# A change to a kernel

A Trainium2 kernel in raw Bass. Each change is traced through the code before it is run; then its result is given, and at the end why.

## The inputs

From the reference program:

~~~python
D_MODEL = 2048
BATCH = 1
SEQ = 256
DEPTH = 1
HEAD_DIM = 128
MIX_WIDTH = D_MODEL
N_HEADS_DIFF = MIX_WIDTH // (2 * HEAD_DIM)
N_HEADS_DIL = MIX_WIDTH // (2 * HEAD_DIM)
DIFF_QK_DIM = HEAD_DIM // 2
DIFF_WIDTH = N_HEADS_DIFF * HEAD_DIM
DIL_WIDTH = N_HEADS_DIL * HEAD_DIM
IN_COLS = 3 * DIFF_WIDTH + 3 * DIL_WIDTH
D_FF = 4 * D_MODEL
DILATION_CONFIGS = ((128, 1), (512, 4), (2048, 16))
BLOCK = 128
ROPE_THETA = 10000.0
LN_EPS = 1e-5
SUBLN_EPS = 1e-5
NEG = -1e30
DEEPNORM_ALPHA = (2.0 * DEPTH) ** 0.25
DEEPNORM_BETA = (8.0 * DEPTH) ** -0.25
kernel_name = "hymba_diffattn_dilated_sqrelu_deepnorm"
_drawn_inputs = setup_inputs
def setup_inputs(seed: int = 0) -> dict:
    key = jax.random.key(seed)
    ks = jax.random.split(key, 16)
    f32 = jnp.float32
    x = jax.random.normal(ks[0], (BATCH, SEQ, D_MODEL), f32)
    w_in = jax.random.normal(ks[1], (DEPTH, D_MODEL, IN_COLS), f32) * D_MODEL ** -0.5
    col_scale = jnp.concatenate([
        jnp.ones((2 * DIFF_WIDTH,), f32), jnp.full((DIFF_WIDTH,), DEEPNORM_BETA, f32),
        jnp.ones((2 * DIL_WIDTH,), f32), jnp.full((DIL_WIDTH,), DEEPNORM_BETA, f32)])
    w_in = w_in * col_scale
    lambda_q1 = 0.1 * jax.random.normal(ks[2], (DEPTH, DIFF_QK_DIM), f32)
    lambda_k1 = 0.1 * jax.random.normal(ks[3], (DEPTH, DIFF_QK_DIM), f32)
    lambda_q2 = 0.1 * jax.random.normal(ks[4], (DEPTH, DIFF_QK_DIM), f32)
    lambda_k2 = 0.1 * jax.random.normal(ks[5], (DEPTH, DIFF_QK_DIM), f32)
    subln_g = 1.0 + 0.02 * jax.random.normal(ks[6], (DEPTH, HEAD_DIM), f32)
    w_out = jax.random.normal(ks[7], (DEPTH, MIX_WIDTH, D_MODEL), f32) * (MIX_WIDTH ** -0.5 * DEEPNORM_BETA)
    ln1_g = 1.0 + 0.02 * jax.random.normal(ks[8], (DEPTH, D_MODEL), f32)
    ln1_b = 0.02 * jax.random.normal(ks[9], (DEPTH, D_MODEL), f32)
    w_ff1 = jax.random.normal(ks[10], (DEPTH, D_MODEL, D_FF), f32) * (D_MODEL ** -0.5 * DEEPNORM_BETA)
    w_ff2 = jax.random.normal(ks[11], (DEPTH, D_FF, D_MODEL), f32) * (D_FF ** -0.5 * DEEPNORM_BETA)
    ln2_g = 1.0 + 0.02 * jax.random.normal(ks[12], (DEPTH, D_MODEL), f32)
    ln2_b = 0.02 * jax.random.normal(ks[13], (DEPTH, D_MODEL), f32)
    return {"x": x, "w_in": w_in, "lambda_q1": lambda_q1, "lambda_k1": lambda_k1,
            "lambda_q2": lambda_q2, "lambda_k2": lambda_k2, "subln_g": subln_g,
            "w_out": w_out, "ln1_g": ln1_g, "ln1_b": ln1_b, "w_ff1": w_ff1,
            "w_ff2": w_ff2, "ln2_g": ln2_g, "ln2_b": ln2_b}
def setup_inputs(seed=0):
    import zlib
    import numpy as np
    out = dict(_drawn_inputs(seed))
    spreads = {}
    factors = {'lambda_k2': 6.302,
     'subln_g': 22.287,
     'ln1_g': 7.801,
     'ln1_b': 7.542,
     'ln2_g': 8.483,
     'ln2_b': 8.076}
    for name, (base, spread) in spreads.items():
        noise = np.random.default_rng([zlib.crc32(name.encode()), seed]).standard_normal(out[name].shape)
        drawn = base * np.exp(spread * noise) if base else spread * noise
        out[name] = __import__('jax').numpy.asarray(drawn.astype(out[name].dtype))
    for name, factor in factors.items():
        out[name] = (out[name] * factor).astype(out[name].dtype)
    return out
~~~

## The kernel

This version passes the check below. Parts that the changes do not touch are left out, as marked.

~~~python
import concourse.bass as bass
import numpy as np
from concourse import mybir
P = 128
F32 = mybir.dt.float32
F32R = mybir.dt.float32r
ALU = mybir.AluOpType
ACT = mybir.ActivationFunctionType
AX = mybir.AxisListType
SEQ, D_MODEL, D_FF, HEAD_DIM = 256, 2048, 8192, 128
TT = SEQ // P
HEADS = D_MODEL // HEAD_DIM
# ... lines 13 to 16 left out
NC = 512
CHUNKS = D_MODEL // NC
CHUNKS_FF = D_FF // NC
# ... lines 20 to 23 left out
PER_GROUP = HEADS // GROUPS
# ... lines 25 to 27 left out
TPC = NC // P
# ... lines 29 to 43 left out
IN_PLAN = []
for group in range(GROUPS):
    pairs = [(which, group, half) for half in range(2) for which in range(2)]
    IN_PLAN += [(2, group, 0)] + sorted(pairs) if group == 0 else pairs + [(2, group, 0)]
IN_UNITS = [(c, k) for c, (which, group, half) in enumerate(IN_PLAN)
            for k in range(UPH if which == 2 else KT // KQ)]
# ... lines 50 to 53 left out
             for i in range(len(IN_PLAN))]
ROPE_CHUNK = [i for i, (which, group, half) in enumerate(IN_PLAN) if which < 2]
VALUE_CHUNK = [i for i, (which, group, half) in enumerate(IN_PLAN) if which == 2]
ROPE_AFTER = [CHUNK_END[i] + (2 if i == 2 else 0) for i in ROPE_CHUNK]
# ... lines 58 to 74 stand in the diff
        order += [(t, True), u]
    order += [t for t in plain if t not in order]
    return [t if isinstance(t, tuple) else (t, False) for t in order]
PASSES = [(part, half) for part in range(2) for half in range(2)]
PAIRS = [(p, t) for p, (part, half) in enumerate(PASSES) for t, fast in pass_order(part, half)]
FAST = [fast for part, half in PASSES for t, fast in pass_order(part, half)]
PASS_START = [min(q for q, (of, t) in enumerate(PAIRS) if of == p) for p in range(len(PASSES))]
PASS_END = [max(q for q, (of, t) in enumerate(PAIRS) if of == p) + 1 for p in range(len(PASSES))]
NTH = [FAST[:q].count(FAST[q]) for q in range(len(PAIRS))]
FAST_END = [FAST[:end].count(True) for end in PASS_END]
PLAIN_END = [end - fast for end, fast in zip(PASS_END, FAST_END)]
PART_END = PASS_END[1]
# ... lines 87 to 100 left out
ALPHA = 2.0 ** 0.25
# ... lines 102 to 111 left out
def constant_table():
    table = np.zeros((P, T_COLS), np.float32)
    table[:, T_ID:T_ID + P] = np.eye(P, dtype=np.float32)
    for at, dim in ((T_ROPE_A, HALF_DIM), (T_ROPE_B, HEAD_DIM)):
# ... lines 116 to 123 left out
    count = np.zeros((SEQ, SEQ))
    for window, dilation in DILATION_CONFIGS:
        count += causal & ((t - u) % dilation == 0) & (t - u <= window)
    for at, added in ((T_MASK_A, np.where(causal, 0.0, NEG)),
                      (T_MASK_B, np.where(count > 0, np.log(np.maximum(count, 1)), NEG))):
# ... lines 129 to 131 left out
def keys_of(tt):
    return slice(0, P) if tt == 0 else slice(P, KEYS)
def hybrid_layer(nc, x, x_turned, w_in, lq1, lk1, lq2, lk2, subln_g, w_out, ln1_g, ln1_b, w_ff1, w_ff2,
                 ln2_g, ln2_b, table, out):
    base = -(-nc.sbuf_base // 64) * 64
    KB = 1024
    def at(name, shape, dtype, offset):
        return nc.alloc_sbuf_tensor_at(name, shape, dtype, offset=base + offset)
    w_raw = at("w_raw", [P, SLOTS, KU * NC], F32, 0)
# ... lines 141 to 152 stand in the diff
    hid = at("hid", [P, 97 * KB // 4], F32R, H0)
    zeros = at("zeros", [P, P], F32, H0)
    ln2_gb = at("ln2_gb", [P, 2, D_MODEL], F32, H0)
    mixT_hi = at("mixT_hi", [P, HEADS, SEQ], F32R, H0)
    mixT_lo = at("mixT_lo", [P, HEADS, SEQ], F32R, H0 + 16 * KB)
    xT = at("xT", [P, KT, 2, SEQ], F32R, H0 + 32 * KB)
    xT_hi, xT_lo = xT[:, :, 0, :], xT[:, :, 1, :]
    ln1_gb = at("ln1_gb", [P, 2, D_MODEL], F32, H0 + 64 * KB)
    side_hi = at("side_hi", [P, SLOTS, KU * NC], F32R, H0 + 32 * KB)
    side_lo = at("side_lo", [P, SLOTS, KU * NC], F32R, H0 + 48 * KB)
    side_raw = at("side_raw", [P, SLOTS, KU * NC], F32, H0 + 80 * KB)
    A0 = H0 + 80 * KB
# ... lines 165 to 169 left out
    qT = at("qT", [P, 2, PER_GROUP, SEQ], F32, X0)
    kT = at("kT", [P, 2, PER_GROUP, SEQ], F32, X0 + 8 * KB)
    v_sb = [at(f"v_sb{n}", [P, TT, NC], F32, X0 + 16 * KB + n * 8 * KB) for n in range(2)]
    probs = at("probs", [P, 2, KEYS], F32, X0 + 20 * KB)
# ... lines 174 to 187 stand in the diff
    final_probs = at("final_probs", [P, KEYS], F32, 48 * KB)
    probsT = at("probsT", [P, KEYS], F32, 48 * KB + 1536)
    o_sb = at("o_sb", [P, TT, P], F32, 48 * KB + 3072)
    squares = at("squares", [P, TT, P], F32, A0 + 22 * KB)
    def part(first, n):
        return small[:, first:first + n]
    neg_max, row_sum = part(0, 4), part(4, 4)
    inv_sums = [part(8, 4), part(100, 4), part(104, 4)]
    diff_scale, sum_sq, o_scale = part(12, 2), part(14, 2), part(16, 2)
    mean_sq, root = part(18, 2), part(20, 2)
# ... lines 198 to 208 left out
    low_ps, high_ps = bank("low_ps", 0, 2 * TT), bank("high_ps", 4, 2 * TT)
# ... lines 210 to 215 left out
    def sem(name):
        sems[name] = nc.alloc_semaphore(name)
        return sems[name]
    w_loaded = [sem(f"w_loaded{s}") for s in range(SLOTS)]
    side_loaded = [sem(f"side_loaded{s}") for s in range(SLOTS)]
    side_rounded, side_split = sem("side_rounded"), sem("side_split")
    half_loaded = [sem(f"half_loaded{k}") for k in range(HALVED)]
    half_rounded, half_split = sem("half_rounded"), sem("half_split")
    w_rounded, w_split, w_used = sem("w_rounded"), sem("w_split"), sem("w_used")
    ident_loaded, tables_loaded = sem("ident_loaded"), sem("tables_loaded")
    x_loaded = [sem(f"x_loaded{k}") for k in range(UPH)]
    lam_loaded, gb1_loaded, gb2_loaded = sem("lam_loaded"), sem("gb1_loaded"), sem("gb2_loaded")
    lam_mult, lam_summed, lam_exped, lam_ready = (
        sem("lam_mult"), sem("lam_summed"), sem("lam_exped"), sem("lam_ready"))
    powers_ready, zeroed = sem("powers_ready"), sem("zeroed")
    y1_loaded, x_rounded, x_split = sem("y1_loaded"), sem("x_rounded"), sem("x_split")
    turned, turn_rounded, turn_split = sem("turned"), sem("turn_rounded"), sem("turn_split")
    proj_done, v_copied = sem("proj_done"), sem("v_copied")
    rope_terms, roped = sem("rope_terms"), sem("roped")
    low_copied, qk_summed, rotated = sem("low_copied"), sem("qk_summed"), sem("rotated")
    scores_done, masked, max_found = sem("scores_done"), sem("masked"), sem("max_found")
    exp_done, sum_inverted = sem("exp_done"), sem("sum_inverted")
    diff_scaled, combined = sem("diff_scaled"), sem("combined")
    probs_turned, probsT_copied = sem("probs_turned"), sem("probsT_copied")
    pv_done, squared = sem("pv_done"), sem("squared")
    mean_ready, root_ready, scale_ready = sem("mean_ready"), sem("root_ready"), sem("scale_ready")
    o_ready, o_turned = sem("o_ready"), sem("o_turned")
    mix_rounded, mix_split = sem("mix_rounded"), sem("mix_split")
    out_done, y1_summed, y1_stats = sem("out_done"), sem("y1_summed"), sem("y1_stats")
    moments, var_ready, std_ready = sem("moments"), sem("var_ready"), sem("std_ready")
    centred, x1_ready = sem("centred"), sem("x1_ready")
    ff1_done, relu_done, hid_squared = sem("ff1_done"), sem("relu_done"), sem("hid_squared")
    hid_copied, hid_summed = sem("hid_copied"), sem("hid_summed")
    hid_turned, hid_rounded, hid_split = sem("hid_turned"), sem("hid_rounded"), sem("hid_split")
    hid_powered, hid_formed = sem("hid_powered"), sem("hid_formed")
    pair_loaded = [sem(f"pair_loaded{s}") for s in range(4)]
    plain_rounded, plain_split, plain_used = sem("plain_rounded"), sem("plain_split"), sem("plain_used")
# ... lines 253 to 258 stand in the diff
    x_d = x.rearrange("b (t p) d -> p (b t) d", p=P)
    out_d = out.rearrange("b (t p) d -> p (b t) d", p=P)
    def by_unit(w):
        return w.rearrange("l (u k p) (c n) -> p (l u) k c n", k=KU, p=P, n=NC)
    w_qk_d = w_in.rearrange("l (u k p) (c n) -> p (l u) k c n", k=KQ, p=P, n=2 * P)
    w_in_d, w_out_d, w_ff1_d = by_unit(w_in), by_unit(w_out), by_unit(w_ff1)
    w_ff2_d = w_ff2.rearrange("l (t p) (h n) -> p (l t) h n", p=P, n=HALF)
# ... lines 266 to 271 left out
    def hid_block(c, b, low):
        first = (HID_AT[c] + (BLOCKS[c] if low else 0) + b) * P
        return hid[:, first:first + P]
    def hid_part(c, low):
        first = (HID_AT[c] + (BLOCKS[c] if low else 0)) * P
# ... lines 277 to 292 left out
    def in_chunk(i):
        g, part = i // 3, i % 3
        return 6 * (g // 2) + 2 * part + g % 2
    def load_chunk_unit(sp, w, u, row, chunk, slot, back=SLOTS):
        if u >= SLOTS:
            sp.wait_ge(w_split, u - (back - 1))
# ... lines 299 to 311 left out
    def load_in_unit(sp, u):
        c, k = IN_UNITS[u]
        which, group, half = IN_PLAN[c]
# ... lines 315 to 321 left out
    def sync_program(sp):
# ... lines 323 to 328 left out
        for u in range(OPENING, U_OUT):
            load_in_unit(sp, u)
            if u in X_AT:
                cols = slice(X_AT.index(u) * KU * P, (X_AT.index(u) + 1) * KU * P)
                sp.wait_ge(x_split, UPH)
                sp.dma_start(y1[:, :, cols], x_d[:, :, cols]).then_inc(y1_loaded, 16)
# ... lines 335 to 356 left out
        for q in range(PART_END, LAST):
            if q != PART_END + 2:
                load_pair(sp, q)
            for n, v in enumerate((ln2_g, ln2_b)):
                if q == PASS_START[3] + 6 + 3 * n:
                    sp.wait_ge(fast_used, 3 * (FAST_END[2] + 2))
                    sp.wait_ge(plain_used, PLAIN_END[2] + 2)
                    sp.dma_start(ln2_gb[:, n, :], v.partition_broadcast(P).rearrange(
                        "p l d -> p (l d)")).then_inc(gb2_loaded, 16)
            if q == PASS_START[3] + 12:
                load_pair(sp, LAST)
        for i in STORE_ORDER:
            tt, cols = LAST_PIECES[i]
            if i in COPIED:
                sp.wait_ge(y2_copied, COPIED.index(i) + 1)
            else:
                sp.wait_ge(y2_ready, i + 1 - len([n for n in COPIED if n < i]))
            sp.dma_start(out_d[:, tt, cols], y1[:, tt, cols]).then_inc(stored, 16)
        sp.wait_ge(stored, 16 * (len(STORE_ORDER) + len(BY_SCALAR)))
    def load_late_unit(sp, i, k):
        n = UPH * i + k
        if n < FF1_PART + SLOTS:
            sp.wait_ge(plain_split, 2 * PLAIN_END[1] - (4 if n < FF1_PART + 2 else 2))
        else:
            sp.wait_ge(w_split, U_FF1 + n - (SLOTS - 1))
        slot = ff1_raw(n)[0]
        sp.dma_start(w_raw[:, slot, :].rearrange("p (k n) -> p k n", k=KU),
                     w_ff1_d[:, k, :, i, :]).then_inc(w_loaded[slot], 16)
    def load_pair(sp, q):
        p, t = PAIRS[q]
        part, half = PASSES[p]
        if q == 0:
            sp.wait_ge(w_used, U_FF1 + UPH)
        elif q == LAST:
            sp.wait_ge(fast_used, 3 * (FAST_END[2] + LAST_AFTER))
            sp.wait_ge(plain_used, PLAIN_END[2] + LAST_AFTER)
        elif q in (1, 2, PART_END, PART_END + 1):
            sp.wait_ge(w_split, U_FF1 + UPH * FF_PARTS[part][1] - (2 if q in (1, PART_END) else 0))
        elif q == PART_END + 2:
            sp.wait_ge(plain_split, 2 * PLAIN_END[1])
        elif q == PART_END + 5:
            sp.wait_ge(w_used, U_FF1 + UPH * CHUNKS_FF)
        elif FAST[q - 3]:
            sp.wait_ge(fast_split, 3 * (NTH[q - 3] + 1))
        else:
            sp.wait_ge(plain_split, 2 * (NTH[q - 3] + 1))
        for n in range(2):
            sp.dma_start(pair_raw(q)[:, n * HALF:(n + 1) * HALF],
                         w_ff2_d[:, t + n, half, :]).then_inc(pair_loaded[PAIR_SLOT[q]], 16)
    def tensor_program(pe):
# ... lines 407 to 433 left out
        def products(u, k, left_hi, left_lo, acc, cols, kts, free=None, tok_done=None, tts=(0, 1),
                     home=None):
# ... lines 436 to 449 left out
        def tok_by_tok(unit, first, count, inside=None):
# ... lines 451 to 478 left out
        def weigh_values(h):
# ... lines 480 to 484 left out
            for tt, key_tile, block in ((0, 0, 0), (1, 0, 1), (1, 1, 2)):
                first = (0 if maps == 2 else SEQ) + tt * P
# ... lines 487 to 613 left out
        after = {(1, UPH - 3): 0, (1, UPH - 2): 1}
# ... lines 615 to 631 left out
        def hidden_unit(i, k, banks):
            if k == 0 and i > 1:
                if i == 2:
                    pe.wait_ge(hid_split, 1)
                elif i == FF_PARTS[1][0]:
                    pe.wait_ge(low_drained, 2)
                elif i == FF_PARTS[1][0] + 1:
                    pe.wait_ge(y2_summed, 3 * 2)
# ... lines 640 to 666 left out
        def three(acc, c, block, right_hi, right_lo, start, stop):
            hi, lo = hid_block(c, block, False), hid_block(c, block, True)
            pe.matmul(acc, hi, right_hi, start=start, stop=False)
            pe.matmul(acc, hi, right_lo, start=False, stop=False)
            return pe.matmul(acc, lo, right_hi, start=False, stop=stop)
        def high_free(p, bank):
            if p in (0, 2):
                pe.wait_ge(hid_summed, FF_PARTS[p // 2][1] - (1 if p == 0 else 2))
            else:
                pe.wait_ge(y2_summed, 3 * (p - 1) + {3: 1, 0: 2, 1: 2, 2: 3}[bank])
        def low_free(p):
            if p in (0, 2):
                pe.wait_ge(hid_summed, FF_PARTS[p // 2][1] - (2 if p == 0 else 1))
            else:
                pe.wait_ge(low_drained, p)
# ... lines 682 to 688 stand in the diff
                cols = slice(n * NC, (n + 1) * NC)
                return sum_hi[:, cols], sum_lo[:, cols]
            def of_own(n):
                cols = slice(n * NC, (n + 1) * NC)
                return own_hi[part][:, cols], own_lo[part][:, cols]
            if half == 0:
                pe.wait_ge(hid_split, c + 1)
# ... lines 696 to 714 stand in the diff
            hi, lo = plain_home(NTH[q])
            first = n * HALF + half * NC
            cols = slice(first + part.start, first + part.stop)
            bank = 2 * tt + half if bank is None else bank
            return three(high_ps[:, bank, part], c, b + 2 * n + tt, hi[:, cols], lo[:, cols],
                         opens, last)
        def plain_group(q):
            p, t = PAIRS[q]
            begun = q > PASS_START[p]
            if PASSES[p][1] == 0:
                pe.wait_ge(hid_split, t // TPC + 1)
            if NTH[q] == (PLAIN_END[p - 1] if p else 0):
                high_free(p, 2)
            for n in range(2):
                pe.wait_ge(plain_split, 2 * NTH[q] + n + 1)
# ... lines 730 to 741 left out
        after = {(0, 0): 2, (0, 2): 3, (0, 5): 4, (1, 0): 5, (1, 1): 6, (1, 3): 7}
# ... lines 743 to 756 left out
        def tail_products(q, tt, half, part=slice(0, NC), bank=None, opens=False):
            pe.wait_ge(plain_split, 2 * (NTH[q] + 1))
# ... lines 759 to 762 left out
        blocks = [(tt, half) for tt in range(TT) for half in range(2)]
        tail = range(len(PAIRS) - TAIL, len(PAIRS))
        for tt, half in blocks[:2]:
            for q in tail[:-1]:
                tail_products(q, tt, half)
        for tt, half in blocks[:2]:
# ... lines 769 to 800 left out
    def scalar_program(act):
        def round_unit(u, slot, lap, back=SLOTS, units=1):
# ... lines 803 to 811 left out
        def ahead_mlp(first, k, back=SLOTS, units=1):
            round_unit(first + (k + SLOTS), k % SLOTS, first // SLOTS + (k // SLOTS + 1),
                       back=back, units=units)
# ... lines 815 to 829 left out
        def rotate(r):
            act.wait_ge(qk_summed, r + 1)
            half = P // maps_of(PER_GROUP * (r // 4)) // 2
# ... lines 833 to 894 left out
        for k in range(HALVED):
            round_opening(k)
            for kk, (loaded, rounded) in enumerate(((half_loaded[k], half_rounded),
# ... lines 898 to 900 left out
                act.activation(w_hi[:, k, cols], w_raw[:, k, cols], ACT.Copy).then_inc(rounded, 1)
# ... lines 902 to 916 left out
        def round_piece(i):
            tt, c = PIECES[i]
            act.wait_ge(turned, i + 1)
            act.activation(x1T_hi[:, c * TPC:(c + 1) * TPC, tt * P:(tt + 1) * P],
                           piece_ps[i % 4].rearrange("p (k t) -> p k t", k=TPC),
                           ACT.Copy).then_inc(turn_rounded, 1)
        last_out = U_OUT + UPH * (CHUNKS - 1)
        def round_side(k):
            act.wait_ge(side_loaded[k], 16)
            act.activation(side_hi[:, k, :], side_raw[:, k, :], ACT.Copy).then_inc(side_rounded, 1)
# ... lines 927 to 944 left out
        def round_first_hidden():
            act.wait_ge(hid_turned, 1)
            act.activation(hid_part(0, False), scores_ps.rearrange("p b n -> p (b n)"),
                           ACT.Copy).then_inc(hid_rounded, 1)
# ... lines 949 to 954 stand in the diff
            act.wait_ge(hid_squared, i + 1)
            act.activation(hid_part(i, False), hidden[:, 0:BLOCKS[i], :].rearrange("p b t -> p (b t)"),
                           ACT.Copy).then_inc(hid_rounded, 1)
        def round_late(n):
            slot, lap = ff1_raw(n)
            act.wait_ge(w_loaded[slot], 16 * lap)
            if n < FF1_PART + SLOTS:
                act.wait_ge(plain_used, PLAIN_END[1] - (1 if n < FF1_PART + 2 else 0))
            else:
                act.wait_ge(w_used, U_FF1 + n - (SLOTS - 1))
            act.activation(w_hi[:, n % SLOTS, :], w_raw[:, slot, :], ACT.Copy).then_inc(w_rounded, 1)
        def round_plain(q):
            n = NTH[q]
            part = PASSES[PAIRS[q][0]][0]
            act.wait_ge(pair_loaded[PAIR_SLOT[q]], 32 * PAIR_LAP[q])
            if n == PLAIN_END[-1] - 1:
                act.wait_ge(w_used, U_FF1 + UPH * CHUNKS_FF)
            elif n in (0, 1, PLAIN_END[1], PLAIN_END[1] + 1):
                act.wait_ge(w_used, U_FF1 + UPH * FF_PARTS[part][1] - (2 if n in (0, PLAIN_END[1]) else 0))
            else:
                act.wait_ge(plain_used, n - 1)
            for b in range(2):
                cols = slice(b * HALF, (b + 1) * HALF)
                act.activation(plain_home(n)[0][:, cols], pair_raw(q)[:, cols], ACT.Copy).then_inc(
# ... lines 979 to 989 stand in the diff
            if part and g == FAST_END[1]:
                act.wait_ge(w_used, U_FF1 + UPH * CHUNKS_FF)
            elif g:
                act.wait_ge(fast_used, 3 * g)
            act.activation(own_hi[part][:, :], pair_raw(q)[:, NC:4 * NC], ACT.Copy).then_inc(
                fast_rounded, 1)
        def round_pair(q):
            if FAST[q]:
                round_sums(q)
                round_own(q)
            else:
                round_plain(q)
# ... lines 1002 to 1009 stand in the diff
        relu_first(1)
        ahead_mlp(U_FF1, UPH - 1)
        for i in range(1, FF_PARTS[0][1]):
# ... lines 1013 to 1020 left out
        round_pair(0)
        round_pair(1)
        copy_low_part(FF_PARTS[0][1] - 1)
        for q in range(2, 6):
# ... lines 1025 to 1033 stand in the diff
            for k in range(UPH if i < FF_PARTS[1][1] - 1 else UPH - SLOTS):
                if i > FF_PARTS[1][0] and k == 1:
                    round_hidden(i - 1)
                round_late(UPH * i + k + SLOTS)
            if i < FF_PARTS[1][1] - 1:
                copy_low_part(i)
        round_sums(PART_END + 2)
        round_pair(PART_END)
        round_pair(PART_END + 1)
        copy_low_part(FF_PARTS[1][1] - 1)
        round_own(PART_END + 2)
        for q in range(PART_END + 3, PART_END + 6):
            round_pair(q)
# ... lines 1047 to 1054 stand in the diff
            act.activation(var_eps[:, tt:tt + 1], mean_var[:, 2 * tt + 1:2 * tt + 2], ACT.Copy,
                           bias=EPS).then_inc(var_ready, 1)
            if tt == 1:
                act.wait_ge(y2_scaled, 1)
                act.activation(y1[:, 0, LAST_PIECES[2][1]], high_ps[:, 1, :], ACT.Copy).then_inc(
                    y2_copied, 1)
            act.wait_ge(std_ready, TT + tt + 1)
            act.activation(diag[tt][:, :], ident_t[:, :], ACT.Copy, scale=inv_std[:, tt:tt + 1]).then_inc(
                diag_ready, 1)
        for n, i in enumerate(SCALED):
            tt, cols = LAST_PIECES[i]
            act.wait_ge(y2_scaled, n + 2)
            act.activation(y1[:, tt, cols], low_ps[:, n, 0:cols.stop - cols.start],
                           ACT.Copy).then_inc(y2_copied, 1)
        for i in BY_SCALAR:
            tt, cols = LAST_PIECES[i]
            act.wait_ge(y2_copied, SCALED.index(i) + 2)
            act.dma_start(out_d[:, tt, cols], y1[:, tt, cols]).then_inc(stored, 16)
    def vector_program(dve):
        def split_unit(u, slot, units=1):
            dve.wait_ge(w_rounded, u + 1)
            dve.tensor_tensor(w_lo[:, slot, :], w_raw[:, slot, :], w_hi[:, slot, :].bitcast(F32),
                              ALU.subtract).then_inc(w_split, units)
        def split_spare(n, u, slot, hi):
            dve.wait_ge(w_rounded, u + 1)
            dve.tensor_tensor(spare_lo[:, n, :], w_raw[:, slot, :], hi[:, n, :].bitcast(F32),
                              ALU.subtract).then_inc(w_split, 1)
        def ahead(first, k, units=1):
            split_unit(first + (k + SLOTS), k % SLOTS, units)
        def split_x(i):
            dve.wait_ge(x_rounded, i + 1)
            hi, lo = (t[:, i * KU:(i + 1) * KU, :] for t in (xT_hi, xT_lo))
            dve.tensor_tensor(lo, x_raw[:, i * KU:(i + 1) * KU, :], hi.bitcast(F32),
                              ALU.subtract).then_inc(x_split, 1)
# ... lines 1089 to 1091 left out
        def sum_qk(r):
            dve.wait_ge(low_copied, r + 1)
            dve.tensor_tensor(qk_sum[:, :, :], in_banks(ROPE_CHUNK[r])[:, :, 0:SEQ],
                              qk_sum[:, :, :], ALU.add).then_inc(qk_summed, 1)
            dve.wait_ge(qk_summed, r + 1)
            dve.tensor_tensor(qk_cos[:, :, :], qk_sum[:, :, :], rope_table(r, 0),
                              ALU.mult).then_inc(rope_terms, 1)
        def rope(r):
            dve.wait_ge(rotated, r + 1)
            dve.tensor_tensor(qk_rot[:, :, :], qk_rot[:, :, :], rope_table(r, 1),
                              ALU.mult).then_inc(rope_terms, 1)
            dve.wait_ge(rope_terms, 2 * r + 2)
            which, group, half = IN_PLAN[ROPE_CHUNK[r]]
            dst = (qT, kT)[which][:, group % 2, 2 * half:2 * half + 2, :]
            dve.tensor_tensor(dst, qk_cos[:, :, :], qk_rot[:, :, :], ALU.add).then_inc(roped, 1)
# ... lines 1107 to 1226 left out
        def tok_stats(n, tt, y, summed, stat_done):
            dve.wait_ge(summed, TT * n + tt + 1)
            cols = slice(n * NC, (n + 1) * NC)
            first = tt * CHUNKS * 6 + n * 6
# ... lines 1231 to 1270 left out
        def split_side(k):
            dve.wait_ge(side_rounded, k + 1)
            dve.tensor_tensor(side_lo[:, k, :], side_raw[:, k, :], side_hi[:, k, :].bitcast(F32),
                              ALU.subtract).then_inc(side_split, 1)
# ... lines 1275 to 1304 left out
        def square_first():
            dve.wait_ge(relu_done, TT)
            dve.tensor_tensor(relu[:, :, :], relu[:, :, :], relu[:, :, :], ALU.mult).then_inc(
                hid_squared, 1)
        def split_first_hidden():
            dve.wait_ge(hid_rounded, 1)
            dve.tensor_tensor(hid_part(0, True), scores_ps.rearrange("p b n -> p (b n)"),
                              hid_part(0, False).bitcast(F32), ALU.subtract).then_inc(hid_split, 1)
        def hidden_whole():
            return hidden[:, 0:2 * TPC, :].rearrange("p (k h) t -> p k (h t)", h=TT)
        def sum_hidden(i):
            whole = hidden_whole()
            dve.wait_ge(hid_copied, i)
            dve.tensor_tensor(whole, banks_of(i)[:, :, 0:SEQ], whole, ALU.add).then_inc(hid_summed, 1)
        def square_hidden(i):
            whole = hidden_whole()
            fast = i in FAST_CHUNKS
            dve.wait_ge(hid_summed, i)
            dve.scalar_tensor_tensor(out=whole, in0=whole, scalar=0.0, in1=whole, op0=ALU.max,
                                     op1=ALU.mult).then_inc(hid_powered if fast else hid_squared, 1)
            if not fast:
# ... lines 1326 to 1339 stand in the diff
                              hid_part(i, False).bitcast(F32), ALU.subtract).then_inc(hid_split, 1)
        def split_late(n):
            dve.wait_ge(w_rounded, U_FF1 + n + 1)
# ... lines 1343 to 1355 stand in the diff
                                  ALU.subtract).then_inc(plain_split, 1)
        def sum_pair(q):
            g, raw = NTH[q], pair_raw(q)
            dve.wait_ge(pair_loaded[PAIR_SLOT[q]], 32 * PAIR_LAP[q])
            if g:
                dve.wait_ge(fast_used, 3 * g - 2)
            dve.tensor_tensor(sum_raw[:, 0:2 * NC].rearrange("p (b n) -> p b n", b=2),
                              raw[:, NC:3 * NC].rearrange("p (b n) -> p b n", b=2),
                              raw[:, 0:NC].unsqueeze(1).to_broadcast([P, 2, NC]),
                              ALU.add).then_inc(fast_summed, 1)
            dve.wait_ge(fast_summed, 3 * g + 1)
            if g:
                dve.wait_ge(fast_used, 3 * g - 1)
            dve.tensor_tensor(sum_raw[:, 2 * NC:3 * NC], sum_raw[:, 0:NC], raw[:, 2 * NC:3 * NC],
                              ALU.add).then_inc(fast_summed, 1)
            dve.wait_ge(fast_summed, 3 * g + 2)
            dve.tensor_tensor(sum_raw[:, 3 * NC:4 * NC], sum_raw[:, 2 * NC:3 * NC],
                              raw[:, 3 * NC:4 * NC], ALU.add).then_inc(fast_summed, 1)
        def split_sums(q):
            g = NTH[q]
            for n in range(2):
                cols = slice(2 * n * NC, 2 * (n + 1) * NC)
                dve.wait_ge(fast_rounded, 3 * g + n + 1)
                dve.tensor_tensor(sum_lo[:, cols], sum_raw[:, cols], sum_hi[:, cols].bitcast(F32),
                                  ALU.subtract).then_inc(fast_split, 1)
        def split_own(q):
            g, part = NTH[q], PASSES[PAIRS[q][0]][0]
            dve.wait_ge(fast_rounded, 3 * g + 3)
            dve.tensor_tensor(own_lo[part][:, :], pair_raw(q)[:, NC:4 * NC],
                              own_hi[part][:, :].bitcast(F32), ALU.subtract).then_inc(fast_split, 1)
        def split_pair(q):
            if FAST[q]:
                sum_pair(q)
                split_sums(q)
                split_own(q)
# ... lines 1391 to 1434 stand in the diff
            dve.tensor_tensor(y1[:, tt, cols].rearrange("p (b n) -> p b n", b=count),
                              y1[:, tt, cols].rearrange("p (b n) -> p b n", b=count),
                              high_ps[:, 2 * tt + first:2 * tt + first + count, :],
                              ALU.add).then_inc(tail_summed, 1)
            dve.wait_ge(tail_summed, summed)
        def add_last(n):
            dve.wait_ge(tail_done, 4 + n)
            bank, ps = ((3, slice(0, NC)), (0, slice(NC // 2, NC)))[n]
            cols = slice(HALF + NC + ps.start, HALF + NC + ps.stop)
            dve.tensor_tensor(y1[:, 1, cols], y1[:, 1, cols], high_ps[:, bank, ps], ALU.add).then_inc(
                tail_summed, 1)
            dve.wait_ge(tail_summed, 4 + n)
            first = (2 * CHUNKS - 1 + n) * 6
            cols = slice(HALF + NC + n * NC // 2, HALF + NC + (n + 1) * NC // 2)
            dve.bn_stats(stats[:, first:first + 6], y1[:, 1, cols]).then_inc(y2_stats, 1)
        def final_stats(tt, n):
            first = tt * CHUNKS * 6 + n * 6
            dve.bn_stats(stats[:, first:first + 6], y1[:, tt, n * NC:(n + 1) * NC]).then_inc(y2_stats, 1)
# ... lines 1453 to 1469 left out
        split_pair(0)
        split_pair(1)
        sum_hidden(FF_PARTS[0][1] - 1)
        split_pair(2)
        split_pair(3)
        square_hidden(FF_PARTS[0][1] - 1)
        split_pair(4)
        split_pair(5)
        split_hidden(FF_PARTS[0][1] - 1)
# ... lines 1479 to 1494 stand in the diff
                    split_hidden(i - 1)
                split_late(UPH * i + k + SLOTS)
            if i < FF_PARTS[1][1] - 1:
                sum_hidden(i)
                square_hidden(i)
        sum_pair(PART_END + 2)
        split_sums(PART_END + 2)
        split_pair(PART_END)
        split_pair(PART_END + 1)
        sum_hidden(FF_PARTS[1][1] - 1)
        split_own(PART_END + 2)
        split_pair(PART_END + 3)
        square_hidden(FF_PARTS[1][1] - 1)
        split_pair(PART_END + 4)
        split_pair(PART_END + 5)
        split_hidden(FF_PARTS[1][1] - 1)
# ... lines 1511 to 1524 stand in the diff
        add_tail(0, 0, 1, 1, 1)
        final_stats(0, 2)
        add_tail(0, 1, 1, 2, 2)
        final_stats(0, 3)
        final_moments(0, 6)
        for cols in front:
            centre(1, 0, cols, y1, ln2_gb)
        add_tail(1, 0, 1, 3, 3)
        final_stats(1, 2)
        finish_norm(1, count + 1, 0, front[0], y1, ln2_gb, y2_ready)
# ... lines 1535 to 1546 left out
    def gpsimd_program(pool):
        pool.wait_ge(powers_ready, 2)
        def rms_scale(h):
            pool.wait_ge(squared, h + 1)
            pool.tensor_tensor(mean_sq, sum_sq, eps_sum, ALU.add).then_inc(mean_ready, 1)
# ... lines 1552 to 1554 left out
            pool.tensor_tensor(o_scale, root, inv_sums[h % 3][:, 0:4:2], ALU.mult).then_inc(scale_ready, 1)
        def norm_scale(norm):
            for tt in range(TT):
                n = TT * norm + tt + 1
                if norm == 0:
                    pool.wait_ge(moments, n)
                    pool.tensor_scalar(var_eps[:, tt:tt + 1], mean_var[:, 2 * tt + 1:2 * tt + 2], EPS,
                                       None, ALU.add).then_inc(var_ready, 1)
# ... lines 1563 to 1566 left out
        pool.dma_start(ident_t[:, :], table[:, 0:P]).then_inc(ident_loaded, 16)
# ... lines 1568 to 1614 left out
~~~

## The check

Each version is built for the chip and then run in the instruction-level simulator with its race detector on. The run must end, and the outputs must be finite and agree with the reference within bounds. A version can fail by a data race, a semaphore race, a deadlock, NaN or inf, wrong values, a read of memory that it has not written, or a refusal by the build. The simulator fills memory that was never written with NaN and refuses most reads of bytes that still belong to an earlier tile. The race detector takes semaphore waits and drains, with what follows from them, as order. Queue order serves between TensorE's matmuls and transposes, except in the row-tile case below; on another engine it does not order a compute instruction's write after an earlier compute instruction's read, whatever the distance. It also counts as data races, when nothing orders them, two engines on one PSUM bank and 32-partition quadrant, reads included; two matmuls from different row tiles of one tiling mode into one bank and quadrant; and two Pool instructions in which different Q7 cores both read or both write the same 16 partitions, the cores being counted from each operand's start partition. A wait on an engine's compute instruction covers its earlier compute instructions. Most reads of SBUF or PSUM bytes last written under another tensor's name are refused, padding included.

## Change 1, to the kernel above

~~~diff
--- before.py
+++ after.py
@@ -58,17 +58,16 @@
 VALUES_AFTER = [CHUNK_END[i] for i in VALUE_CHUNK]
 FF_PARTS = ((0, 7), (7, 16))
 FAST_CHUNKS = range(1, CHUNKS_FF - 1)
-MIXED = CHUNKS_FF - 2
-BLOCKS = [12 if c == MIXED else 11 if c in FAST_CHUNKS else 8 for c in range(CHUNKS_FF)]
+DOUBLE = 1
+FAST_PAIRS = [t for c in FAST_CHUNKS for t in ((TPC * c, TPC * c + 2) if c == DOUBLE else (TPC * c + 2,))]
+BLOCKS = [2 * TPC + 3 * len([t for t in FAST_PAIRS if t // TPC == c]) for c in range(CHUNKS_FF)]
 HID_AT = [2 * sum(BLOCKS[FF_PARTS[c >= FF_PARTS[0][1]][0]:c]) for c in range(CHUNKS_FF)]
 HALF = D_MODEL // 2
 FF1_PART = UPH * FF_PARTS[0][1]
 def pass_order(part, half):
     tiles = [t for c in range(*FF_PARTS[part]) for t in (TPC * c, TPC * c + 2)]
-    fast = [t for t in tiles if t % TPC == 2 and t // TPC in FAST_CHUNKS]
+    fast = [t for t in tiles if t in FAST_PAIRS]
     opens_plain = (part, half) == (1, 0)
-    if opens_plain:
-        fast.remove(TPC * MIXED + 2)
     plain = [t for t in tiles if t not in fast]
     order = plain[:2] if opens_plain else []
     for t, u in zip(fast, plain[len(order):]):
@@ -141,12 +140,10 @@
     w_hi = at("w_hi", [P, SLOTS, KU * NC], F32R, 16 * KB)
     w_lo = at("w_lo", [P, SLOTS, KU * NC], F32R, 32 * KB)
     relu = at("relu", [P, TT, NC], F32, 48 * KB)
-    hidden = at("hidden", [P, 12, P], F32, 48 * KB)
-    mid = at("mid", [P, 2, NC], F32, 48 * KB)
-    small = at("small", [P, 128], F32, 54 * KB)
-    diag = [at(f"diag{tt}", [P, P], F32, 53 * KB - 512 * tt) for tt in range(TT)]
-    ident_t = at("ident_t", [P, P], F32, 54 * KB + 512)
-    X0 = 55 * KB
+    hidden = at("hidden", [P, 14, P], F32, 48 * KB)
+    mid = at("mid", [P, 2 * TT, NC], F32, 48 * KB)
+    diag = [at(f"diag{tt}", [P, P], F32, 48 * KB + 512 * tt) for tt in range(TT)]
+    X0 = 56 * KB
     x1T = at("x1T", [P, KT, 2, SEQ], F32R, X0)
     x1T_hi, x1T_lo = x1T[:, :, 0, :], x1T[:, :, 1, :]
     H0 = X0 + 32 * KB
@@ -174,14 +171,16 @@
     x_raw = at("x_raw", [P, KT, SEQ], F32, A0 + 25 * KB)
     y1 = at("y1", [P, TT, D_MODEL], F32, A0 + 25 * KB)
     E0 = H0 + 121 * KB
+    small = at("small", [P, 128], F32, E0 + 8 * KB)
+    ident_t = at("ident_t", [P, P], F32, E0 + 8 * KB + 512)
     sum_raw = at("sum_raw", [P, 4 * NC], F32, E0)
     sum_lo = at("sum_lo", [P, 4 * NC], F32R, E0)
     sum_hi = at("sum_hi", [P, 4 * NC], F32R, H0 + 97 * KB)
     last_hi = at("last_hi", [P, 4 * NC], F32R, X0 + 20 * KB)
     last_lo = at("last_lo", [P, 4 * NC], F32R, H0 + 16 * KB)
     last_raw = at("last_raw", [P, 4 * NC], F32, H0 + 24 * KB)
-    own_hi = [at("own_hi0", [P, 3 * NC], F32R, H0 + 74 * KB), at("own_hi1", [P, 3 * NC], F32R, X0)]
-    own_lo = [at("own_lo0", [P, 3 * NC], F32R, H0 + 80 * KB),
+    own_hi = [at("own_hi0", [P, 3 * NC], F32R, H0 + 77 * KB), at("own_hi1", [P, 3 * NC], F32R, X0)]
+    own_lo = [at("own_lo0", [P, 3 * NC], F32R, H0 + 83 * KB),
               at("own_lo1", [P, 3 * NC], F32R, X0 + 6 * KB)]
     more_raw = [at("more_raw0", [P, 4 * NC], F32, H0 + 89 * KB),
                 at("more_raw1", [P, 4 * NC], F32, X0 + 12 * KB)]
@@ -253,6 +252,7 @@
     fast_summed, fast_rounded = sem("fast_summed"), sem("fast_rounded")
     fast_split, fast_used = sem("fast_split"), sem("fast_used")
     first_copied, mid_made, low_drained = sem("first_copied"), sem("mid_made"), sem("low_drained")
+    low_added = sem("low_added")
     y2_summed, tail_done, tail_summed = sem("y2_summed"), sem("tail_done"), sem("tail_summed")
     y2_stats, y2_ready, stored = sem("y2_stats"), sem("y2_ready"), sem("stored")
     diag_ready, y2_scaled, y2_copied = sem("diag_ready"), sem("y2_scaled"), sem("y2_copied")
@@ -682,7 +682,8 @@
         def fast_group(q):
             p, t = PAIRS[q]
             part, half = PASSES[p]
-            c, g = t // TPC, NTH[q]
+            c, g, b = t // TPC, NTH[q], 2 * (t % TPC)
+            more = 8 if b else 11
             first, last = g == (FAST_END[p - 1] if p else 0), g == FAST_END[p] - 1
             opens = q == PASS_START[p]
             def of_sum(n):
@@ -696,19 +697,19 @@
             if first:
                 low_free(p)
             pe.wait_ge(fast_split, 3 * g + 1)
-            three(low_ps[:, 1, :], c, 9, *of_sum(0), first, last)
-            three(low_ps[:, 2, :], c, 8, *of_sum(1), first, last).then_inc(fast_used, 1)
+            three(low_ps[:, 1, :], c, more + 1, *of_sum(0), first, last)
+            three(low_ps[:, 2, :], c, more, *of_sum(1), first, last).then_inc(fast_used, 1)
             pe.wait_ge(fast_split, 3 * g + 2)
-            three(low_ps[:, 3, :], c, 10, *of_sum(2), first, last)
+            three(low_ps[:, 3, :], c, more + 2, *of_sum(2), first, last)
             pe.wait_ge(fast_split, 3 * g + 3)
-            three(low_ps[:, 0, :], c, 4, *of_own(0), first, last)
+            three(low_ps[:, 0, :], c, b, *of_own(0), first, last)
             if opens:
                 high_free(p, 3)
-            three(high_ps[:, 3, :], c, 7, *of_sum(3), opens, False).then_inc(fast_used, 1)
+            three(high_ps[:, 3, :], c, b + 3, *of_sum(3), opens, False).then_inc(fast_used, 1)
             if opens:
                 high_free(p, 0)
-            three(high_ps[:, 0, :], c, 11 if c == MIXED else 5, *of_own(1), opens, False)
-            three(high_ps[:, 1, :], c, 6, *of_own(2), opens, False).then_inc(fast_used, 1)
+            three(high_ps[:, 0, :], c, b + 1, *of_own(1), opens, False)
+            three(high_ps[:, 1, :], c, b + 2, *of_own(2), opens, False).then_inc(fast_used, 1)
         def plain_products(q, n, tt, half, opens, last, part=slice(0, NC), bank=None):
             p, t = PAIRS[q]
             c, b = t // TPC, 2 * (t % TPC)
@@ -949,6 +950,8 @@
         def copy_low_part(i):
             act.wait_ge(w_used, UPH * i + (U_FF1 + UPH))
             act.wait_ge(hid_split, i)
+            if i == FF_PARTS[1][0]:
+                act.wait_ge(low_added, 2)
             act.activation(hidden[:, 0:2 * TPC, :].rearrange("p (k h) t -> p k (h t)", h=TT),
                            banks_of(i)[:, :, SEQ:2 * SEQ], ACT.Copy).then_inc(hid_copied, 1)
         def round_hidden(i):
@@ -979,11 +982,10 @@
                     plain_rounded, 1)
         def round_sums(q):
             g = NTH[q]
-            act.wait_ge(fast_summed, 3 * g + 1)
-            act.activation(sum_hi[:, 0:2 * NC], sum_raw[:, 0:2 * NC], ACT.Copy).then_inc(fast_rounded, 1)
-            act.wait_ge(fast_summed, 3 * g + 3)
-            act.activation(sum_hi[:, 2 * NC:4 * NC], sum_raw[:, 2 * NC:4 * NC], ACT.Copy).then_inc(
-                fast_rounded, 1)
+            for n in range(2):
+                cols = slice(2 * n * NC, 2 * (n + 1) * NC)
+                act.wait_ge(fast_summed, 3 * g + (1, 3)[n])
+                act.activation(sum_hi[:, cols], sum_raw[:, cols], ACT.Copy).then_inc(fast_rounded, 1)
         def round_own(q):
             g, part = NTH[q], PASSES[PAIRS[q][0]][0]
             act.wait_ge(pair_loaded[PAIR_SLOT[q]], 32 * PAIR_LAP[q])
@@ -1002,8 +1004,14 @@
         def copy_first(p):
             act.wait_ge(fast_used, 3 * FAST_END[p])
             if p:
-                act.wait_ge(low_drained, p)
-            act.activation(mid[:, 0, :], low_ps[:, 0, :], ACT.Copy).then_inc(first_copied, 1)
+                act.wait_ge(low_added, p)
+            act.activation(mid[:, 1, :], low_ps[:, 0, :], ACT.Copy).then_inc(first_copied, 1)
+        def next_pass(p):
+            q = PASS_END[p]
+            round_pair(q - 1)
+            copy_first(p)
+            round_sums(q)
+            round_own(q)
         relu_first(0)
         for k in range(SLOTS, UPH - 1):
             ahead_mlp(U_FF1, k)
@@ -1025,9 +1033,11 @@
             round_pair(q)
         round_hidden(FF_PARTS[0][1] - 1)
         for q in range(6, PART_END):
-            if q in (PASS_END[0] - 1, PASS_END[1] - 1):
-                copy_first(PAIRS[q][0])
-            round_pair(q)
+            if q == PASS_END[0] - 1:
+                next_pass(0)
+            elif q != PASS_START[1]:
+                round_pair(q)
+        copy_first(1)
         for n in range(FF1_PART, FF1_PART + SLOTS):
             round_late(n)
         for i in range(*FF_PARTS[1]):
@@ -1047,8 +1057,9 @@
         round_hidden(FF_PARTS[1][1] - 1)
         for q in range(PART_END + 6, len(PAIRS)):
             if q == PASS_END[2] - 1:
-                copy_first(2)
-            round_pair(q)
+                next_pass(2)
+            elif q != PASS_START[3]:
+                round_pair(q)
         copy_first(3)
         for tt in range(TT):
             act.wait_ge(moments, TT + tt + 1)
@@ -1326,14 +1337,20 @@
                 return
             f = FAST_CHUNKS.index(i)
             dve.wait_ge(hid_powered, f + 1)
-            dve.tensor_tensor(hidden[:, 8:10, :], hidden[:, 5:6, :].to_broadcast([P, 2, P]),
-                              hidden[:, 4:8:3, :], ALU.subtract).then_inc(hid_formed, 1)
-            dve.wait_ge(hid_formed, 2 * f + 1)
-            dve.tensor_tensor(hidden[:, 10, :], hidden[:, 4, :], hidden[:, 9, :],
-                              ALU.subtract).then_inc(hid_formed, 1)
-            dve.wait_ge(hid_formed, 2 * f + 2)
-            dve.tensor_tensor(hidden[:, 11 if i == MIXED else 5, :], hidden[:, 6, :], hidden[:, 10, :],
-                              ALU.subtract).then_inc(hid_squared, 1)
+            pairs = [t for t in FAST_PAIRS if t // TPC == i]
+            for t in pairs:
+                n, b = FAST_PAIRS.index(t), 2 * (t % TPC)
+                more = 8 if b else 11
+                dve.tensor_tensor(hidden[:, more:more + 2, :],
+                                  hidden[:, b + 1:b + 2, :].to_broadcast([P, 2, P]),
+                                  hidden[:, b:b + 4:3, :], ALU.subtract).then_inc(hid_formed, 1)
+                dve.wait_ge(hid_formed, 2 * n + 1)
+                dve.tensor_tensor(hidden[:, more + 2, :], hidden[:, b, :], hidden[:, more + 1, :],
+                                  ALU.subtract).then_inc(hid_formed, 1)
+                dve.wait_ge(hid_formed, 2 * n + 2)
+                ins = dve.tensor_tensor(hidden[:, b + 1, :], hidden[:, b + 2, :], hidden[:, more + 2, :],
+                                        ALU.subtract)
+            ins.then_inc(hid_squared, 1)
         def split_hidden(i):
             dve.wait_ge(hid_rounded, i + 1)
             dve.tensor_tensor(hid_part(i, True), hidden[:, 0:BLOCKS[i], :].rearrange("p b t -> p (b t)"),
@@ -1343,13 +1360,13 @@
             slot = n % SLOTS
             dve.tensor_tensor(w_lo[:, slot, :], w_raw[:, ff1_raw(n)[0], :], w_hi[:, slot, :].bitcast(F32),
                               ALU.subtract).then_inc(w_split, 1)
-        def split_plain(q):
+        def split_plain(q, which=(0, 1)):
             n = NTH[q]
             hi, lo = plain_home(n)
             if n == PLAIN_END[-1] - 1:
                 dve.wait_ge(fast_used, 3 * (FAST_END[2] + LAST_AFTER))
                 dve.wait_ge(plain_used, PLAIN_END[2] + LAST_AFTER)
-            for b in range(2):
+            for b in which:
                 cols = slice(b * HALF, (b + 1) * HALF)
                 dve.wait_ge(plain_rounded, 2 * n + b + 1)
                 dve.tensor_tensor(lo[:, cols], pair_raw(q)[:, cols], hi[:, cols].bitcast(F32),
@@ -1391,44 +1408,46 @@
             else:
                 split_plain(q)
         def drain_low(p):
+            dve.wait_ge(first_copied, p + 1)
+            dve.tensor_tensor(mid[:, 0, :], mid[:, 1, :], low_ps[:, 3, :], ALU.subtract).then_inc(
+                mid_made, 1)
+            dve.wait_ge(mid_made, 2 * p + 1)
+            dve.tensor_tensor(mid[:, 3, :], mid[:, 0, :], low_ps[:, 2, :], ALU.subtract).then_inc(
+                mid_made, 1)
+            dve.wait_ge(mid_made, 2 * p + 2)
+            dve.tensor_tensor(mid[:, 0:4:2, :], low_ps[:, 1:2, :].to_broadcast([P, 2, NC]),
+                              mid[:, 0:4:3, :], ALU.subtract).then_inc(low_drained, 1)
+        def half_of(p):
+            return slice(PASSES[p][1] * HALF, (PASSES[p][1] + 1) * HALF)
+        def add_low(p):
+            dve.wait_ge(low_drained, p + 1)
+            if p < len(PASSES) - 1:
+                dve.wait_ge(y2_summed, 3 * (p + 1))
+            mine = y1[:, :, half_of(p)]
+            dve.tensor_tensor(mine, mine, mid[:, :, :].rearrange("p (t b) n -> p t (b n)", t=TT),
+                              ALU.add).then_inc(low_added, 1)
+        def add_high(p, blocks):
             part, half = PASSES[p]
-            front = slice(half * HALF, half * HALF + NC)
-            back = slice(half * HALF + NC, (half + 1) * HALF)
-            alpha = 1.0 if part else ALPHA
-            dve.wait_ge(first_copied, p + 1)
-            dve.tensor_tensor(mid[:, 1, :], low_ps[:, 3, :], mid[:, 0, :], ALU.subtract).then_inc(
-                mid_made, 1)
-            dve.scalar_tensor_tensor(out=y1[:, 0, back], in0=y1[:, 0, back], scalar=alpha,
-                                     in1=low_ps[:, 0, :], op0=ALU.mult, op1=ALU.add)
-            dve.wait_ge(mid_made, 4 * p + 1)
-            dve.tensor_tensor(mid[:, 0, :], low_ps[:, 2, :], mid[:, 1, :], ALU.add).then_inc(mid_made, 1)
-            dve.tensor_tensor(mid[:, 1, :], low_ps[:, 1, :], mid[:, 1, :], ALU.add).then_inc(mid_made, 1)
-            dve.wait_ge(mid_made, 4 * p + 2)
-            dve.scalar_tensor_tensor(out=y1[:, 1, back], in0=y1[:, 1, back], scalar=alpha,
-                                     in1=mid[:, 0, :], op0=ALU.mult, op1=ALU.subtract)
-            dve.wait_ge(mid_made, 4 * p + 3)
-            dve.scalar_tensor_tensor(out=y1[:, :, front], in0=y1[:, :, front], scalar=alpha,
-                                     in1=mid[:, 1, :].unsqueeze(1).to_broadcast([P, TT, NC]),
-                                     op0=ALU.mult, op1=ALU.add).then_inc(mid_made, 1)
-            dve.wait_ge(mid_made, 4 * p + 4)
-            dve.tensor_tensor(y1[:, 1, front], y1[:, 1, front], low_ps[:, 2, :], ALU.add).then_inc(
-                low_drained, 1)
-        def add_high(p):
-            dve.wait_ge(low_drained, p + 1)
             dve.wait_ge(plain_used, PLAIN_END[p])
-            for first, count in ((3, 1), (0, 2), (2, 1)):
-                col = PASSES[p][1] * HALF + (first % 2) * NC
+            for first, count in blocks:
+                col = half * HALF + (first % 2) * NC
                 mine = y1[:, first // 2, col:col + count * NC].rearrange("p (b n) -> p b n", b=count)
-                dve.tensor_tensor(mine, mine, high_ps[:, first:first + count, :], ALU.add).then_inc(
-                    y2_summed, 1)
+                dve.scalar_tensor_tensor(out=mine, in0=mine, scalar=1.0 if part else ALPHA,
+                                         in1=high_ps[:, first:first + count, :], op0=ALU.mult,
+                                         op1=ALU.add).then_inc(y2_summed, 1)
+        HIGH = [(3, 1), (0, 2), (2, 1)]
         def end_pass(p):
             q = PASS_END[p]
+            split_pair(q - 1)
+            sum_pair(q)
             drain_low(p)
-            sum_pair(q)
-            split_pair(q - 1)
             split_sums(q)
             split_own(q)
-            add_high(p)
+            add_high(p, HIGH[:2])
+            split_plain(q + 1, (0,))
+            add_high(p, HIGH[2:])
+            split_plain(q + 1, (1,))
+            add_low(p)
         def add_tail(tt, first, count, done, summed):
             dve.wait_ge(tail_done, done)
             cols = slice(HALF + first * NC, HALF + (first + count) * NC)
@@ -1479,16 +1498,15 @@
         for q in range(6, PART_END):
             if q == PASS_END[0] - 1:
                 end_pass(0)
-            elif q == PASS_END[1] - 1:
-                drain_low(1)
+            elif q not in (PASS_START[1], PASS_START[1] + 1):
                 split_pair(q)
-            elif q != PASS_START[1]:
-                split_pair(q)
+        drain_low(1)
         for n in range(FF1_PART, FF1_PART + 2):
             split_late(n)
-        add_high(1)
+        add_high(1, HIGH)
         for n in range(FF1_PART + 2, FF1_PART + SLOTS):
             split_late(n)
+        add_low(1)
         for i in range(*FF_PARTS[1]):
             for k in range(UPH if i < FF_PARTS[1][1] - 1 else UPH - SLOTS):
                 if i > FF_PARTS[1][0] and k == 1:
@@ -1511,14 +1529,15 @@
         for q in range(PART_END + 6, len(PAIRS)):
             if q == PASS_END[2] - 1:
                 end_pass(2)
-                dve.wait_ge(y2_summed, 3 * 3)
-            elif q != PASS_START[3]:
+                dve.wait_ge(low_added, 3)
+            elif q not in (PASS_START[3], PASS_START[3] + 1):
                 split_pair(q)
             if q - PASS_START[3] in (3, 5, 7, 9):
                 n, tt = divmod((q - PASS_START[3] - 3) // 2, TT)
                 final_stats(tt, n)
         drain_low(3)
-        dve.wait_ge(low_drained, 4)
+        add_low(3)
+        dve.wait_ge(low_added, 4)
         dve.wait_ge(gb2_loaded, 32)
         count = len(PIECES)
         front = [cols for t, cols in LAST_PIECES if t == 0]
~~~

### Trace

1. The diff, hunk by hunk.
 - Constants: `MIXED` goes. `DOUBLE = 1` and `FAST_PAIRS` arrive, with new `BLOCKS`, `HID_AT` and `pass_order`.
 - Layout: `hidden` 14 blocks, `mid` 8 KB, `diag` at 48 KB, `X0` 56 KB, `small` and `ident_t` above `sum_raw`, `own_*0` moved 3 KB.
 - Semaphore `low_added` is new.
 - `fast_group`: block indices from `b` and `more`.
 - Scalar: a wait in `copy_low_part`, `round_sums` as a loop, `copy_first` into `mid[:, 1]`, `next_pass`.
 - Vector: `square_hidden` per pair, `split_plain(which)`, `drain_low`, `add_low`, `add_high`, `end_pass`, and the pass loops.

2. Pass orders. Part 0 holds tiles 0..26 step 2. Fast: 4, 6, 10, 14, 18, 22, 26 (7). Plain: 0, 2, 8, 12, 16, 20, 24 (7). The order is F P seven times. Pass 0 is q 0..13 and pass 1 is q 14..27, so `PART_END` stays 28. Pass 2 is P P then F P eight times, q 28..45. Pass 3 is F P eight times, then P P, q 46..63. `PLAIN_END` is [7, 14, 24, 34] and `FAST_END` [7, 14, 22, 30]. Before, part 0 had 6 fast and 8 plain, so pass 1 ended F24 P25 P26 P27, with `PLAIN_END[1]` 16. Now it ends F24 P25 F26 P27. Constants tied to that ending need a check (step 8).

3. Space. Part 0 uses 8 + 14 + 5·11 = 77 double blocks, 77 KB; `own_hi0` starts at 77, `own_lo0` ends at 89, where `more_raw0` begins. Part 1 uses 96 KB of 97. `E0` is 209 KB, `sum_raw` ends at 217, and `ident_t` ends at 218 KiB = 223232 bytes plus `base`. The old top was 216 KiB = 221184. The Trainium skill's SBUF page gives 224 KiB active, 229376 bytes, leaving 6144 less `base`; its 208 usable was already exceeded. Tenants on the left-out lines cannot be checked.

4. `square_hidden`. Chunk 1 has t=4 (n=0, b=0, more=11) and t=6 (n=1, b=4, more=8). `hid_formed` waits are 1, 2, then 3, 4; chunk 2 has n=2, waits 5, 6. The overwrite of block b+1 follows the wait on the instruction that read it. The increment on the last `ins` covers the uncounted write of block 1. `fast_group` uses the same `more`. Chunk 1 has no plain tile now, so the overwritten blocks 1 and 5 are never read as plain.

5. Does `drain_low` keep the arithmetic? mid0 = low0 − low3; mid3 = low0 − low3 − low2; then mid0 = low1 − low0 + low3 and mid2 = low1 − mid3 = low1 − low0 + low3 + low2; mid1 = low0. These are the four old corrections for tt0 front, tt1 back, tt1 front and tt0 back. The view `p (t b) n` puts them in those places. Each instruction has one PSUM input. `mid_made` rises by 2 per pass and the waits are 2p+1 and 2p+2. `add_high` applies ALPHA once, and `add_low` waits for `y2_summed` 3(p+1).

6. Is `mid` reused safely? `copy_first(p)` waits `low_added` p, and the vector waits on `first_copied`, so write after read is ordered. Could `copy_first(2)` overwrite chunk 15's hidden under `split_hidden`? `fast_used` 66 needs `fast_split` of q=44, issued by the vector after `split_hidden(15)`; a wait on it covers that read. `copy_low_part(7)` waits `low_added` 2. `diag` follows `std_ready`, downstream of `low_added` 4.

7. Pass ends. `end_pass(0)` splits 13, sums 14, drains, then splits 15 in two parts; scalar rounds 13, copies, rounds 14, then 15. Besides the scalar work ahead of them, `plain_rounded` 15 and 16 need only `plain_used` 6 and the load of 15, which waits on q=12's `fast_split`. PE at q=14 needs `low_drained` 1 and `y2_summed` 1, 2, and q=15 needs 3, all produced without PE progress in pass 1. No cycle is met here.

8. Raw buffers at the end of pass 1. `load_pair` reuses after q−3, a ring of three. q=1 and 2 wait on `w_split` (less 2 for q=1), which frees w_raw by halves; q=0 waits on `w_used` alone. So q=1, 4, ..., 25 lie in the first half of `w_raw`, q=2, ..., 26 in the second, and q=0, ..., 27 outside it. `PART_END` (28) and 29 take the same two waits, which agrees. `pair_raw` itself is left out.

9. Then `load_late_unit` writes `w_raw` under `plain_split, 2 * PLAIN_END[1] - (4 if n < FF1_PART + 2 else 2)`. Old values: 28 covers plain 0..13, ending at q=25; 30 covers q=26. This is exactly the last pair in each half. New values: 24 covers plain 0..11, whose last is q=23 (plain indices 7..13 are q=15, 17, ..., 27). 26 covers q=25.

10. Does anything else protect q=25 and q=26? `load_pair(27)` waits `fast_split` 3·(12+1) = 39, which covers q=24. Nothing printed on the sync queue waits for q=25's second reader before n=28 is loaded: `split_plain(25)` reads `pair_raw` and raises `plain_split` to 25 and 26, above 24. For the next two units, value 26 is reached at the end of split 25, while `sum_pair(26)`, `round_own(26)` and `split_own(26)` still read the second half; they count on `fast_summed` and `fast_split`, which `load_late_unit` never waits on. Lines 335 to 356 are left out, but the wait within the printed function was exact before and is now two pairs and one pair short.

11. Consequence: the DMA of unit 28 writes bytes that scalar and vector read for q=25, and units 30 and 31 write over q=26's raw. No semaphore path joins them. `round_late`'s `plain_used` wait governs only rounding, not the load.

12. Weighing: values, `mid` reuse and pass ends close. The unordered DMA writes into `w_raw` at the hand-over from pass 1 hold on every schedule as a missing order, whatever the timing. The forecast is a data race, met before any comparison of outputs.

Verdict before the run: it fails with a data race (chance of passing: 6 in 100).

### Result

The version failed with a data race.

~~~text
RaceCondition: Single-core race (core 0)
WRITE(w_raw_49) without proper synchronization with prior op READ(w_raw_49) which is DVE instruction #580, but this WRITE is only synchronized with DVE instructions through #579. The current op is SDMA packets on HWDGE queue of SP (qSPDynamicHW) engines 0,1,2,3,4,5,6,7,8,9,10,11,12,13,14,15 (#259 on engine 0).
Prior Instruction I-9855 : DVE TensorTensor wait:S[plain_rounded]>=25 out=[dt.float32r@w_lo_51_set:[[4096, 128], [1, 1024]]] in=[dt.float32@w_raw_49_set:[[4096, 128], [1, 1024]], dt.float32@w_hi_50_set:[[4096, 128], [1, 1024]]] op=AluOpType.subtract  update:S[plain_split]++1
Current Instruction I-578 :  SP DMACopy wait:S[plain_split]>=24 out=[dt.float32@w_raw_49_set:[[4096, 128], [512, 2], [1, 512]]] in=[dt.float32@in_w_ff1_set+3584:[[8192, 128], [1048576, 2], [1, 512]]] queue=qSPDynamicHW mode=Copy oob_is_err=True cce_op=AluOpType.bypass single_packet=False ant_dge_precooked=True  update:S[w_loaded0]+=16
~~~

## Trying a fix

Steps 9 to 11 found this. The SP write waits for `plain_split` 24; DVE #580, waiting for `plain_rounded` 25, is q=25's first-half read. The first two late units need `plain_split` 26, the next two `fast_split` 42, because q=26 is now fast.

~~~diff
--- before.py
+++ after.py
@@ -376,6 +376,8 @@
     def load_late_unit(sp, i, k):
         n = UPH * i + k
-        if n < FF1_PART + SLOTS:
-            sp.wait_ge(plain_split, 2 * PLAIN_END[1] - (4 if n < FF1_PART + 2 else 2))
+        if n < FF1_PART + 2:
+            sp.wait_ge(plain_split, 2 * (PLAIN_END[1] - 1))
+        elif n < FF1_PART + SLOTS:
+            sp.wait_ge(fast_split, 3 * FAST_END[1])
         else:
             sp.wait_ge(w_split, U_FF1 + n - (SLOTS - 1))
~~~

Count 26 covers both splits of q=25 and, through `plain_rounded`, its scalar reads. Count 42 follows `split_own(26)`, its earlier sums and, through `fast_rounded`, `round_own(26)`. Neither count needs a late unit, so a deadlock is unlikely unless the left-out sync lines place a needed pair load behind them. A second fault in the new layout, `mid` reuse or left-out constants may still show; the printed waits support a pass. Chance of passing: 80 in 100.

The patched version passed the check.

The run confirms that the two waits close the missing order and that no left-out sync line turns them into a deadlock in the check; the patched version was not run on a chip. It does not test either hunk line alone, so the `fast_split` 42 wait is argued, not proven. The patch cures the fault and keeps the whole change. No overlap that was safe is lost beyond the grain of two units per wait used before.

## Why change 1 failed

The message reports a DMA write into `w_raw` that nothing orders after an earlier DVE read of the same bytes. The check takes semaphore waits and drains, with what follows from them, as order, and the printed wait stops short of that read.

With `PLAIN_END[1]` at 16, the same line waited for 28 and 30. Those counts ended at plain indices 13 and 14, which were q=25 and q=26, so each half of `w_raw` was free when its late units were loaded. The line held only while both of these pairs were plain.

A chip would be exposed too: the Trainium skill's DMA page says waits happen only on the issuing sequencer, so new weights can land before q=25 is rounded or split. That outcome is not run.

The trace in hindsight. The forecast was right, by the real cause. Steps 9 and 10 decided it.

Step 5 is false in "`add_low` waits for `y2_summed` 3(p+1)": the guard `if p < len(PASSES) - 1` limits that to p = 0, 1, 2, and p=3 has no such wait.

Steps 10 and 11 misnumber the units. The message's `[512, 2]` gives `KU` = 2, so `w_ff1` has 2048 / (2·128) = 8 units per chunk and chunk 7 starts at unit 56. The unit called 28 is 56, and those called 30 and 31 are 58 and 59. Step 10 also miscounts `round_own(26)`, which counts on `fast_rounded`; `load_late_unit` did not wait on that either.

Step 8 inferred the homes with `pair_raw` left out, and step 10 left lines 335 to 356 open; the message settles both for q=25. The second fault, units 58 and 59 over q=26, rests on the left-out `pair_raw` and `ff1_raw` and is not named by any run; the patched version lacks it, waiting for `fast_split` 42. Its pass also settles the space and pass-end doubts for the check.

To carry over. When a change reorders work between two kinds that count on different semaphores, find the last tenant of each reused buffer again and check that every wait written as an offset from one kind's total still reaches that tenant's last reader.
